# A change to a kernel

A Trainium2 kernel in Tile for eight cores. Each change is traced through the code before it is run; then its result is given, and at the end why.

## The inputs

From the reference program:

~~~python
D_MODEL = 1024
BATCH = 1
SEQ = 1024
DEPTH = 2
HEAD_DIM = 64
DIFF_HEADS = D_MODEL // (4 * HEAD_DIM)
FOX_HEADS = D_MODEL // (2 * HEAD_DIM)
DIFF_QK = DIFF_HEADS * 2 * HEAD_DIM
DIFF_V = DIFF_HEADS * 2 * HEAD_DIM
FOX_QK = FOX_HEADS * HEAD_DIM
FOX_V = FOX_HEADS * HEAD_DIM
ATTN_IN_SPLIT = (DIFF_QK, DIFF_QK, DIFF_V, FOX_QK, FOX_QK, FOX_V, FOX_HEADS)
ATTN_IN_WIDTH = sum(ATTN_IN_SPLIT)
ATTN_OUT_WIDTH = DIFF_V + FOX_V
Q_BLOCK = 128
FORGET_BIAS_INIT = 3.0
RNN_BLOCK_W = 128
RNN_WIDTH = (4 * D_MODEL // 3) // RNN_BLOCK_W * RNN_BLOCK_W
RNN_BLOCKS = RNN_WIDTH // RNN_BLOCK_W
CONV_WIDTH = 4
RG_C = 8.0
D_FF = 4 * D_MODEL
PLE_DIM = 256
N_ATTN_LAYERS = (DEPTH + 1) // 2
N_REC_LAYERS = DEPTH // 2
NORM_EPS = 1e-6
SUBLN_EPS = 1e-5
kernel_name = "hybrid_diff_fox_rglru_block"
~~~

## The kernel

This version passes the check below.

~~~python
import math
import numpy as np
import ml_dtypes
from concourse import mybir
import concourse.bass as bass
from concourse.libnrt import PhysicalAddress, get_dma_mask_from_physical, logical_to_physical_core_id
from concourse.kernels.custom_comms.operand import DstId, remote_transfer
BF = mybir.dt.bfloat16
F32 = mybir.dt.float32
ACT = mybir.ActivationFunctionType
ALU = mybir.AluOpType
AX = mybir.AxisListType
ET = mybir.EngineType
G8 = [list(range(8))]
NEG = -1.0e30
LAM0 = 0.8 - 0.6 * math.exp(0.0)
RING = 16
NENG = 8
def input_shard_spec():
    tok = ("core_a", "core_b", "hbm")
    return {"x": (None, tok, None), "p": (None, None, tok, None)}
def _phys(logical, node_id_4):
    return logical_to_physical_core_id(logical, node_id_4, trn_type="TRN2")
def _to_rank0(arm):
    rank = arm.logical % 8
    dst = _phys(arm.logical - rank, arm.node_id_4)
    free = get_dma_mask_from_physical(int(arm) % 128, dst)
    engines = [e for e in range(16) if free >> e & 1][:NENG]
    assert len(engines) == NENG, (arm, free)
    return rank, PhysicalAddress.from_phys(dst), sum(1 << e for e in engines)
def _tables():
    bf = ml_dtypes.bfloat16
    qi = np.arange(128)
    eye = np.eye(128, dtype=np.float32)
    maskN = np.where(qi[None, :] > qi[:, None], NEG, 0.0)
    cb = np.concatenate([eye, maskN, np.ones((128, 128))], axis=1).astype(bf)
    tri = (qi[:, None] <= qi[None, :]).astype(np.float32)
    cf = np.concatenate([tri, np.ones((128, 128)), eye], axis=1).astype(np.float32)
    pc = np.zeros((8, 128, 20), np.float32)
    aug = np.zeros((8, 12, 1024), np.float32)
    tpos = np.arange(1024)
    for r in range(8):
        pc[r, :, 0:8] = (np.arange(8) < r)[None, :]
        if r > 0:
            pc[r, :, 8 + r - 1] = 1.0
        pc[r, :, 16] = 1.0 if r == 0 else 0.0
        pc[r, :, 17] = 0.0 if r == 0 else 1.0
        sl = 2.0 ** (-8.0 * (r // 2 + 1) / 4)
        aug[r, 0:3] = 1.0
        aug[r, 3] = -sl * 128 * (tpos // 128)
        aug[r, 4] = -sl * (tpos % 128)
        aug[r, 6] = sl * 128 * (tpos // 128)
        aug[r, 7] = sl * (tpos % 128)
        aug[r, 9:12] = 1.0
    sel = np.zeros((10, 10, 128), np.float32)
    for n in range(10):
        sel[n, n] = 1.0
    return cb, cf, pc, aug.astype(bf), sel.reshape(10, 1280).astype(bf)
def kernel(tc, ins, outs):
    nc = tc.nc
    PS = bass.MemoryType.PSUM
    cb_np, cf_np, pc_np, aug_np, sel_np = _tables()
    t_cb = nc.inline_tensor(cb_np, name="cb_tab")
    t_cf = nc.inline_tensor(cf_np, name="cf_tab")
    t_pc = nc.inline_tensor(pc_np, name="pc_tab")
    t_aug = nc.inline_tensor(aug_np, name="aug_tab")
    t_sel = nc.inline_tensor(sel_np, name="sel_tab")
    pid = nc.sync.partition_id()
    with (
        tc.tile_pool(name="cst", bufs=1) as cst,
        tc.tile_pool(name="wst", bufs=RING) as wst,
        tc.tile_pool(name="psa", bufs=4, space=PS) as psa,
        tc.manual_schedule(engines={ET.PE, ET.Activation, ET.DVE, ET.Pool, ET.SP}),
    ):
        _body(tc, nc, ins, outs, cst, wst, psa, pid, t_cb, t_cf, t_pc, t_aug, t_sel)
def _body(tc, nc, ins, outs, cst, wst, psa, pid, t_cb, t_cf, t_pc, t_aug, t_sel):
    V_, S_, P_, T_ = nc.vector, nc.scalar, nc.gpsimd, nc.tensor
    dma = nc.sync.dma_start
    cnt = [0]
    def nm(s):
        cnt[0] += 1
        return f"{s}_{cnt[0]}"
    def pa(shape=(128, 512), dt=F32):
        return psa.tile(list(shape), dt, name=nm("pa"), tag="pa")
    def pb(dt=F32):
        return psb.tile([128, 1024], dt, name=nm("pb"), tag="pb")
    YS = [slice(0, 512), slice(512, 768), slice(768, 1024)]
    def ytiles():
        return [psf.tile([128, 512], F32, name=nm("y"), tag="y")[:, 0:sl.stop - sl.start] for sl in YS]
    def wtile(dt=BF):
        return wst.tile([128, 4096 if dt == BF else 2048], dt, name=nm("w"), tag="w")
    def load_rows(src, r0, nk):
        t = wtile()
        v = t[:, 0:nk * 1024].rearrange("p (k n) -> p k n", n=1024)
        s = src[r0:r0 + nk * 128, :].rearrange("(k p) n -> p k n", p=128)
        for k in range(nk):
            dma(out=v[:, k], in_=s[:, k])
        return v
    def load_cols(src, c0, n, then=None):
        t = wtile()
        v = t[:, 0:8 * n].rearrange("p (k n) -> p k n", n=n)
        s = src[:, c0:c0 + n].rearrange("(k p) n -> p k n", p=128)
        for k in range(0, 8, 2):
            dma(out=v[:, k:k + 2], in_=s[:, k:k + 2])
            if k == 2 and then is not None:
                then()
        return v
    def exchange(i, out, in_, **pat):
        inc = cc.remote_dma_broadcast_einops(out, in_, remote_sem=cc.sems[i], **pat)
        cc.wait_inc(cc.sems[i], inc, acquire=[out])
    gscr = cst.tile([128, 8], BF, name="gscr")
    gscr32 = cst.tile([128, 1], F32, name="gscr32")
    def gate_loads(i, src):
        dma(out=gscr[:, i:i + 1] if src.dtype == BF else gscr32[:], in_=src)
    def filler(n, rhs):
        ps = pa()
        for _ in range(n):
            T_.matmul(ps[:], ident, rhs, start=True, stop=True)
    sA = tc.tile_pool(name="sA", bufs=1)
    sa = sA.__enter__()
    evD = sa.tile([128, 8, 128], BF, name="evD")
    evF = sa.tile([128, 8, 64], BF, name="evF")
    evH = cst.tile([128, 8, 30], BF, name="evH")
    evC = cst.tile([128, 8, 20], F32, name="evC")
    xgt = [wtile(), wtile()]
    xg = [xgt[j // 2][:, (j % 2) * 2048:(j % 2 + 1) * 2048].rearrange("p (r f) -> p r f", r=8) for j in range(4)]
    ccm = tc.collective(replica_groups=G8, shared_outs=xg + [evD[:], evF[:], evH[:], evC[:]], sems=8)
    cc = ccm.__enter__()
    wqk = sa.tile([128, 8, 256], BF, name="wqk")
    wv = sa.tile([128, 8, 193], BF, name="wv")
    def wcols(c0):
        return ins["attn_w_in"][0, :, c0].rearrange("(k p) n -> p k n", p=128)
    xo = cst.tile([128, 1024], BF, name="xo")
    cb = cst.tile([128, 384], BF, name="cb")
    ident, mN, onesb = cb[:, 0:128], cb[:, 128:256], cb[:, 256:384]
    prow0 = sa.tile([8, 128], BF, name="prow0")
    dma(out=xo[:], in_=ins["x"][0, :, :])
    dma(out=cb[:], in_=t_cb[:, :])
    dma(out=prow0[:], in_=ins["ln_mix_pre"][0, :].rearrange("(k p) -> k p", p=128))
    dma(out=wqk[:, :, 0:64], in_=wcols(bass.ds(pid * 64, 64)))
    dma(out=wqk[:, :, 64:128], in_=wcols(bass.ds(pid * 64 + 1536, 64)))
    dma(out=wqk[:, :, 128:192], in_=wcols(bass.ds(pid * 64 + 512, 64)))
    dma(out=wqk[:, :, 192:256], in_=wcols(bass.ds(pid * 64 + 2048, 64)))
    qTd = sa.tile([70, 1024], BF, name="qTd")
    kTd = sa.tile([70, 1024], BF, name="kTd")
    qTf = sa.tile([70, 1024], BF, name="qTf")
    kTf = sa.tile([70, 1024], BF, name="kTf")
    dma(out=qTd[64:70, :], in_=t_aug[bass.ds(pid, 1), 0:6, :].rearrange("o r t -> (o r) t"))
    dma(out=kTd[64:70, :], in_=t_aug[bass.ds(pid, 1), 6:12, :].rearrange("o r t -> (o r) t"))
    gbc = cst.tile([128, 6, 1024], BF, name="gbc")
    for i, (n, l) in enumerate([("ple_norm", 0), ("ple_norm", 1), ("ln_mix_post", 0), ("ln_mlp_post", 0), ("ln_mix_post", 1), ("ln_mlp_post", 1)]):
        dma(out=gbc[0:1, i, :], in_=ins[n][l:l + 1, :])
    mineX = [sa.tile([128, 256], BF, name=f"mineX{j}") for j in range(4)]
    S_.preload_act_table_set("natural_log_exp_and_others")
    eps6 = cst.tile([128, 1], F32, name="eps6")
    V_.memset(eps6[:], 1e-6)
    tiny = cst.tile([128, 1], F32, name="tiny")
    V_.memset(tiny[:], 1e-30)
    mhalf = cst.tile([128, 8], F32, name="mhalf")
    V_.memset(mhalf[:], -0.5)
    zeros8 = cst.tile([128, 8], F32, name="zeros8")
    V_.memset(zeros8[:], 0.0)
    kc = sa.tile([128, 8, 70], BF, name="kc")
    qc = sa.tile([128, 8, 70], BF, name="qc")
    P_.memset(kc[:], 0.0)
    P_.memset(qc[:], 0.0)
    P_.memset(kc[:, :, 67:70], 1.0)
    P_.memset(qc[:, :, 64:67], 1.0)
    junk = sa.tile([128, 1024], BF, name="junk", tag="jk")
    ss = sa.tile([128, 2], F32, name="ss")
    rs = sa.tile([128, 1], F32, name="rs")
    V = sa.tile([128, 8, 193], BF, name="V")
    z18 = sa.tile([128, 18], F32, name="z18")
    g0 = sa.tile([128, 8], F32, name="g0")
    S_.activation(junk[:, 0:512], xo[:, 0:512], ACT.Square, scale=1.0 / 32, accum_out=ss[:, 0:1])
    V_.scalar_tensor_tensor(junk[:, 512:1024], xo[:, 512:1024], 1.0 / 1024, xo[:, 512:1024], op0=ALU.mult, op1=ALU.mult, accum_out=ss[:, 1:2])
    V_.scalar_tensor_tensor(rs[:], ss[:, 0:1], 1e-6, ss[:, 1:2], op0=ALU.add, op1=ALU.add)
    P_.tensor_tensor(rs[:], rs[:], mhalf[:, 0:1], ALU.pow)
    pp0 = pa((128, 8), BF)
    T_.transpose(pp0[:], prow0[:], cb[0:8, 0:8])
    V_.tensor_copy(g0[:], pp0[:])
    filler(4, xo[:, 0:512])
    rsh = sa.tile([128, 1], BF, name="rsh")
    rsl = sa.tile([128, 1], F32, name="rsl")
    dgh = sa.tile([128, 128], BF, name="dgh")
    dgl = sa.tile([128, 128], BF, name="dgl")
    V_.tensor_copy(rsh[:], rs[:])
    V_.tensor_scalar(dgh[:], ident, rs[:], None, op0=ALU.mult)
    V_.tensor_tensor(rsl[:], rs[:], rsh[:], ALU.subtract)
    V_.tensor_scalar(dgl[:], ident, rsl[:], None, op0=ALU.mult)
    for j in range(4):
        hp = pa((128, 256))
        for i in range(2):
            k = 2 * j + i
            T_.matmul(hp[:, i * 128:(i + 1) * 128], xo[:, k * 128:(k + 1) * 128], dgh[:], start=(i == 0), stop=False)
            T_.matmul(hp[:, i * 128:(i + 1) * 128], xo[:, k * 128:(k + 1) * 128], dgl[:], start=False, stop=(i == 1))
        for i in range(2):
            k = 2 * j + i
            if j % 2 == 0:
                V_.tensor_scalar(mineX[j][:, i * 128:(i + 1) * 128], hp[:, i * 128:(i + 1) * 128], g0[:, k:k + 1], None, op0=ALU.mult)
            else:
                S_.mul(mineX[j][:, i * 128:(i + 1) * 128], hp[:, i * 128:(i + 1) * 128], g0[:, k:k + 1])
        exchange(j, xg[j], mineX[j][:], repeat="R p f -> S p R f")
    filler(4, xo[:, 0:512])
    for i in range(6):
        P_.partition_broadcast(gbc[:, i, :], gbc[0:1, i, :])
    P_.tensor_scalar(ss[:], ss[:], 1.0, 0.0, op0=ALU.mult, op1=ALU.add)
    gate_loads(0, mineX[3][:, 0:1])
    dma(out=wv[:, :, 64:65], in_=wcols(bass.ds(pid + 3072, 1)))
    dma(out=wv[:, :, 0:64], in_=wcols(bass.ds(pid * 64 + 2560, 64)))
    dma(out=wv[:, :, 65:193], in_=wcols(bass.ds((pid // 2) * 128 + 1024, 128)))
    prow = sa.tile([128, 128], BF, name="prow")
    V_.memset(prow[:], 0.0)
    dma(out=prow[0:8, :], in_=ins["ln_mix_pre"][1, :].rearrange("(k p) -> k p", p=128))
    dma(out=prow[16:32, :], in_=ins["ln_mlp_pre"][:, :].rearrange("l (k p) -> (l k) p", p=128))
    dma(out=prow[32:72, :], in_=ins["rec_conv_w"][0, :, :].rearrange("t (k p) -> (t k) p", p=128))
    dma(out=prow[72:82, :], in_=ins["rec_a_param"][0:1, :].rearrange("o (k p) -> (o k) p", p=128))
    dma(out=prow[82:83, :], in_=ins["diff_subln"][0:1, :])
    dma(out=prow[83:93, :], in_=ins["rec_conv_b"][0:1, :].rearrange("o (k p) -> (o k) p", p=128))
    bfg = sa.tile([128, 1], BF, name="bfg")
    dma(out=bfg[:], in_=ins["attn_b_forget"][0:1, bass.ds(pid, 1)].to_broadcast([128, 1]))
    cf = cst.tile([128, 384], F32, name="cf")
    dma(out=cf[:], in_=t_cf[:, :])
    tri32, ones32, id32 = cf[:, 0:128], cf[:, 128:256], cf[:, 256:384]
    lqk = cst.tile([128, 4, 64], BF, name="lqk")
    for i, n in enumerate(["diff_lambda_q1", "diff_lambda_k1", "diff_lambda_q2", "diff_lambda_k2"]):
        dma(out=lqk[:, i, :], in_=ins[n][0:1, :].to_broadcast([128, 64]))
    wout = [load_rows(ins["attn_w_out"][0], 0, 4), load_rows(ins["attn_w_out"][0], 512, 4)]
    wproj = wtile()[:].rearrange("p (l k n) -> p l k n", l=2, k=2)
    for l in range(2):
        dma(out=wproj[:, l], in_=ins["ple_w_proj"][l, :, :].rearrange("(k p) n -> p k n", p=128))
    pl = cst.tile([128, 2, 256], BF, name="pl")
    dma(out=pl[:], in_=ins["p"][:, 0, :, :].rearrange("l t c -> t l c"))
    pcm = cst.tile([128, 20], F32, name="pcm")
    dma(out=pcm[:], in_=t_pc[bass.ds(pid, 1), :, :].rearrange("o p f -> (o p) f"))
    bias3 = cst.tile([128, 2, 128], BF, name="bias3")
    P_.memset(bias3[:], 0.0)
    for i, n in enumerate(["rec_bx", "rec_ba"]):
        dma(out=bias3[0:10, i, :], in_=ins[n][0, :].rearrange("(n p) -> n p", p=128))
    sel = cst.tile([128, 10, 128], BF, name="sel")
    P_.memset(sel[:], 0.0)
    dma(out=sel[0:10, :, :], in_=t_sel[:, :].rearrange("r (n t) -> r n t", n=10))
    qks = {}
    for qk in range(2):
        for half in range(2):
            qks[qk, half] = pa()
    for j in range(4):
        for qk in range(2):
            for i in range(2):
                for half in range(2):
                    T_.matmul(qks[qk, half][:].rearrange("p (r t) -> p r t", r=4), wqk[:, 2 * j + i, qk * 128:(qk + 1) * 128],
                              xg[j][:, half * 4:half * 4 + 4, i * 128:(i + 1) * 128], start=(j == 0 and i == 0), stop=(j == 3 and i == 1))
    def evac(eng, dst, qk, half, lo):
        o, i = dst[0:64, half * 512:half * 512 + 512], qks[qk, half][lo:lo + 64, :]
        if eng is S_:
            S_.mul(o, i, 0.125 if qk == 0 else 1.0)
        else:
            V_.tensor_scalar(o, i, 0.125 if qk == 0 else 1.0, None, op0=ALU.mult)
    sP = tc.tile_pool(name="sP", bufs=3)
    sp = sP.__enter__()
    psB = tc.tile_pool(name="psb", bufs=2, space=bass.MemoryType.PSUM)
    psb = psB.__enter__()
    zp = pb()
    def z_mm(j):
        for i in range(2):
            for tb in range(8):
                T_.matmul(zp[:, tb:tb + 1], xg[j][:, tb, i * 128:(i + 1) * 128], wv[:, 2 * j + i, 64:65],
                          start=(j == 0 and i == 0 and tb == 0), stop=(j == 3 and i == 1 and tb == 7))
    evac(V_, qTd, 0, 1, 0)
    evac(S_, qTd, 0, 0, 0)
    evac(V_, kTd, 1, 0, 0)
    evac(S_, kTd, 1, 1, 0)
    evac(V_, qTf, 0, 0, 64)
    evac(S_, kTf, 1, 0, 64)
    evac(V_, qTf, 0, 1, 64)
    evac(S_, kTf, 1, 1, 64)
    z_mm(0)
    z_mm(1)
    def v_x(tb):
        ps = pa()
        for k in range(8):
            T_.matmul(ps[:, 0:193], xg[k // 2][:, tb, (k % 2) * 128:(k % 2 + 1) * 128], wv[:, k, :], start=(k == 0), stop=(k == 7))
        S_.copy(V[:, tb, :], ps[:, 0:193])
        P_.memset(V[:, tb, 64:65], 1.0)
    pcol = cst.tile([128, 128], F32, name="pcol")
    g_mix1 = pcol[:, 0:8]
    g_mlp = [pcol[:, 16:24], pcol[:, 24:32]]
    bf32 = sa.tile([128, 1], F32, name="bf32")
    e18 = sa.tile([128, 18], F32, name="e18")
    def pcol_prep():
        pp = pa((128, 128), BF)
        T_.transpose(pp[:], prow[:], ident)
        V_.tensor_copy(pcol[:], pp[:])
        V_.tensor_copy(bf32[:], bfg[:])
    def fox_prep0():
        V_.tensor_scalar(z18[:, 0:8], zp[:, 0:8], bf32[:], None, op0=ALU.add)
        V_.tensor_copy(z18[:, 8:18], pcol[:, 72:82])
    def fox_ln():
        S_.activation(e18[:], z18[:], ACT.Abs)
        S_.activation(e18[:], e18[:], ACT.Exp, scale=-1.0)
        S_.activation(e18[:], e18[:], ACT.Ln, bias=1.0)
    lf = sa.tile([128, 18], F32, name="lf")
    ex = sa.tile([128, 8], F32, name="ex")
    cc32 = sa.tile([128, 8], F32, name="cc32")
    ls4 = cst.tile([128, 10], F32, name="ls4")
    def fox_prep1():
        V_.scalar_tensor_tensor(lf[:], z18[:], 0.0, e18[:], op0=ALU.min, op1=ALU.subtract)
        V_.tensor_scalar(ls4[:], lf[:, 8:18], 4.0, None, op0=ALU.mult)
        V_.memset(ex[:, 0:1], 0.0)
        V_.tensor_tensor_scan(ex[:, 1:8], lf[:, 0:7], zeros8[:, 0:7], 0.0, op0=ALU.add, op1=ALU.add)
        cps = pa((128, 8), F32)
        T_.matmul(cps[:], tri32, lf[:, 0:8], start=True, stop=False)
        T_.matmul(cps[:], ones32, ex[:], start=False, stop=True)
        return cps
    def fox_prep2(cps):
        V_.tensor_copy(cc32[:], cps[:])
        for i in range(3):
            P_.tensor_copy(qc[:, :, 67 + i], cc32[:])
            P_.tensor_scalar(kc[:, :, 64 + i], qc[:, :, 67 + i], -1.0, None, op0=ALU.mult)
            if i < 2:
                P_.tensor_tensor(cc32[:], cc32[:], qc[:, :, 67 + i], ALU.subtract)
    def fox_prep3(cols, dst, copy):
        rp = pa((128, 1024), BF)
        for b in range(8):
            T_.transpose(rp[0:70, b * 128:(b + 1) * 128], cols[:, b, :], ident)
        copy(dst[64:70, :], rp[64:70, :])
    mineD = sa.tile([128, 8, 128], BF, name="mineD")
    mineF = sa.tile([128, 8, 64], BF, name="mineF")
    db = sa.tile([128, 4, 128], BF, name="db")
    oT = sa.tile([128, 8, 128], BF, name="oT")
    blocks = [(0, i) for i in (7, 6, 0, 5, 1, 4, 2, 3)] + [(1, i) for i in range(7, -1, -1)]
    st = {}
    def a_nat(b):
        m, i = blocks[b]
        qT, kT = ((qTd, kTd), (qTf, kTf))[m]
        w = (i + 1) * 128
        q = qT[0:70, i * 128:(i + 1) * 128]
        sn = pb()
        for c in range(0, w, 512):
            e = min(c + 512, w)
            T_.matmul(sn[:, c:e], q, kT[0:70, c:e], start=True, stop=(e != w))
        T_.matmul(sn[:, w - 128:w], ident, mN, start=False, stop=True)
        nmx = sp.tile([128, 1], F32, name=nm("nmx"), tag="nmx")
        V_.tensor_reduce(nmx[:], sn[:, 0:w], axis=AX.X, op=ALU.max, negate=True)
        pN = sp.tile([128, 1024], BF, name=nm("pN"), tag="pN")
        S_.activation(pN[:, 0:w], sn[:, 0:w], ACT.Exp, bias=nmx[:])
        st[b] = (w, pN)
    def a_tr(b):
        w, pN = st[b]
        tT = pa((128, 1024), BF)
        for c in range(0, w, 128):
            T_.transpose(tT[:, c:c + 128], pN[:, c:c + 128], ident)
        pT = sp.tile([128, 1024], BF, name=nm("pT"), tag="pT", bufs=3)
        V_.tensor_copy(pT[:, 0:w], tT[:, 0:w])
        st[b] = (w, pT)
    def a_pv(b):
        m, i = blocks[b]
        w, pT = st.pop(b)
        c0, vw, sc, oc, mine = ((64, 129, 0, 1, mineD), (0, 65, 64, 0, mineF))[m]
        o = pa((128, 256), F32)
        for j in range(i + 1):
            T_.matmul(o[:, 0:vw], pT[:, j * 128:(j + 1) * 128], V[:, j, c0:c0 + vw], start=(j == 0), stop=(j == i))
        rc = sp.tile([128, 1], F32, name=nm("rc"), tag="rc")
        V_.reciprocal(rc[:], o[:, sc:sc + 1])
        S_.mul(mine[:, i, :], o[:, oc:oc + vw - 1], rc[:])
    nlam = cst.tile([128, 1], F32, name="nlam")
    sg8 = cst.tile([128, 1], F32, name="sg8")
    lt = sa.tile([128, 2, 64], F32, name="lt")
    lsum = sa.tile([128, 2], F32, name="lsum")
    def lam_prep(part):
        if part == 0:
            P_.tensor_tensor(lt[:], lqk[:, 0:4:2, :], lqk[:, 1:4:2, :], ALU.mult)
            P_.tensor_scalar(sg8[:], pcol[:, 82:83], 1.0 - LAM0, 0.0, op0=ALU.mult, op1=ALU.add)
        elif part == 1:
            V_.tensor_reduce(lsum[:], lt[:], axis=AX.X, op=ALU.add)
            S_.activation(lsum[:], lsum[:], ACT.Exp)
        else:
            V_.scalar_tensor_tensor(nlam[:], lsum[:, 1:2], -LAM0, lsum[:, 0:1], op0=ALU.add, op1=ALU.subtract)
    d32 = sa.tile([128, 4, 128], F32, name="d32")
    dsq = sa.tile([128, 4, 128], F32, name="dsq")
    dss = sa.tile([128, 4], F32, name="dss")
    def combine1():
        evv = evD[:].rearrange("p (h m) f -> p h m f", m=2)
        P_.tensor_scalar(d32[:], evv[:, :, 1, :], nlam[:], 0.0, op0=ALU.mult, op1=ALU.add)
        P_.tensor_tensor(d32[:], d32[:], evv[:, :, 0, :], ALU.add)
        P_.tensor_tensor(dsq[:], d32[:], d32[:], ALU.mult)
    def combine2():
        V_.tensor_reduce(dss[:], dsq[:], axis=AX.X, op=ALU.add)
        V_.tensor_scalar(dss[:], dss[:], 1.0 / 128, 1e-5, op0=ALU.mult, op1=ALU.add)
        P_.tensor_tensor(dss[:], dss[:], mhalf[:, 0:4], ALU.pow)
    def combine3():
        V_.tensor_tensor(db[:], d32[:], dss[:].unsqueeze(2).to_broadcast([128, 4, 128]), ALU.mult)
    cps = None
    pre0 = {}
    def load_mlp(l, c):
        return load_cols(ins["mlp_w_up"][l], c * 512, 512), load_rows(ins["mlp_w_down"][l], c * 512, 4)
    pre0[0] = load_mlp(0, 0)
    pre0[1] = load_mlp(0, 1)
    for s in range(19):
        if s == 0:
            pcol_prep()
        if s < 16:
            a_nat(s)
        if s == 0:
            z_mm(2)
            z_mm(3)
            fox_prep0()
        for tb in range(3 * s, min(3 * s + 3, 8)):
            v_x(tb)
        if s == 1:
            fox_ln()
        if s == 2:
            cps = fox_prep1()
        if s == 3:
            fox_prep2(cps)
        if s == 5:
            fox_prep3(kc, kTf, V_.tensor_copy)
        if s == 6:
            fox_prep3(qc, qTf, S_.copy)
        if 2 <= s <= 17:
            a_tr(s - 2)
        if s >= 3:
            a_pv(s - 3)
        if s in (4, 8, 9):
            lam_prep((4, 8, 9).index(s))
        if s == 10:
            exchange(4, evD[:], mineD[:], rearrange="R P S F -> S P R F")
            gate_loads(1, evD[:, 7, 0:1])
            combine1()
    def f_exchange():
        exchange(5, evF[:], mineF[:], rearrange="R P S F -> S P R F")
        gate_loads(2, evF[:, 7, 0:1])
    wu2 = load_cols(ins["mlp_w_up"][0], 1024, 512, then=f_exchange)
    pre0[2] = (wu2, load_rows(ins["mlp_w_down"][0], 1024, 4))
    psB.__exit__(None, None, None)
    psF = tc.tile_pool(name="psf", bufs=4, space=bass.MemoryType.PSUM)
    psf = psF.__enter__()
    ehs = {}
    def ple_a(l, pool):
        tp = pa((128, 256), BF)
        for k in range(2):
            T_.transpose(tp[:, k * 128:(k + 1) * 128], pl[:, l, k * 128:(k + 1) * 128], ident)
        pT2 = pool.tile([128, 256], BF, name=nm("plT"))
        V_.tensor_copy(pT2[:], tp[:])
        return pT2
    def ple_b(l, pool, pT2):
        ej = pool.tile([128, 1024], BF, name=nm("ej"), tag="jk")
        es = pool.tile([128, 2], F32, name=nm("es"))
        eps = [pa(), pa()]
        for hf in range(2):
            sl = slice(hf * 512, (hf + 1) * 512)
            for k in range(2):
                T_.matmul(eps[hf][:], pT2[:, k * 128:(k + 1) * 128], wproj[:, l, k, sl], start=(k == 0), stop=(k == 1))
            S_.activation(ej[:, sl], eps[hf][:], ACT.Square, scale=1.0 / 32, accum_out=es[:, hf:hf + 1])
        return eps, es
    def ple_c(l, eps, es):
        er = cst.tile([128, 1024], BF, name=nm("er"))
        r1 = cst.tile([128, 1], F32, name=nm("er1"))
        for hf in range(2):
            sl = slice(hf * 512, (hf + 1) * 512)
            V_.tensor_tensor(er[:, sl], eps[hf][:], gbc[:, l, sl], ALU.mult)
        V_.scalar_tensor_tensor(r1[:], es[:, 0:1], eps6[:], es[:, 1:2], op0=ALU.add, op1=ALU.add)
        P_.tensor_tensor(r1[:], r1[:], mhalf[:, 0:1], ALU.pow)
        ehs[l] = (er, r1)
    def ple_scale(l):
        er, r1 = ehs[l]
        V_.tensor_scalar(er[:], er[:], r1[:], 0.5, op0=ALU.mult, op1=ALU.mult)
    combine2()
    pT0 = ple_a(0, sa)
    combine3()
    filler(3, wout[0][:, 0, 0:512])
    tpf = pa((128, 512), BF)
    for k in range(4):
        T_.transpose(tpf[:, k * 128:(k + 1) * 128], evF[:, 2 * k:2 * k + 2, :].rearrange("p a b -> p (a b)"), ident)
    S_.copy(oT[:, 4:8, :], tpf[:].rearrange("p (k t) -> p k t", k=4))
    ep0 = ple_b(0, sa, pT0)
    m = ytiles()
    def out_half(hf, first):
        for y, sl in zip(m, YS):
            for k in range(4):
                T_.matmul(y, oT[:, 4 * hf + k, :], wout[hf][:, k, sl], start=(first and k == 0), stop=(not first and k == 3))
    out_half(1, True)
    tpd = pa((128, 512), BF)
    for k in range(4):
        T_.transpose(tpd[:, k * 128:(k + 1) * 128], db[:, k, :], ident)
    V_.tensor_scalar(oT[:, 0:4, :], tpd[:].rearrange("p (k t) -> p k t", k=4), sg8[:], None, op0=ALU.mult)
    out_half(0, False)
    ple_c(0, *ep0)
    sP.__exit__(None, None, None)
    sA.__exit__(None, None, None)
    sB = tc.tile_pool(name="sB", bufs=1)
    sb = sB.__enter__()
    class H:
        pass
    def evac_T(hT, tp, q, gain):
        dst = hT[:, 2 * q:2 * q + 2, :]
        src = tp[:].rearrange("p (k t) -> p k t", k=2)
        if gain is None:
            if q % 2 == 0:
                V_.tensor_copy(dst, src)
            else:
                S_.copy(dst, src)
        elif q % 2 == 0:
            V_.tensor_tensor(dst, src, gain[:, 2 * q:2 * q + 2].unsqueeze(2).to_broadcast([128, 2, 128]), ALU.mult)
        else:
            for k in range(2):
                S_.mul(hT[:, 2 * q + k, :], tp[:, k * 128:(k + 1) * 128], gain[:, 2 * q + k:2 * q + k + 1])
    def tr_q(hb, q):
        tp = pa((128, 256), BF)
        for k in range(2):
            kk = 2 * q + k
            T_.transpose(tp[:, k * 128:(k + 1) * 128], hb[:, kk * 128:(kk + 1) * 128], ident)
        return tp
    def post_norm(y, g, h, hb, epst, gain, warm=0, keep=True):
        hp = [pa(), pa()]
        for k in range(8):
            T_.matmul(hp[k // 4][:, (k % 4) * 128:(k % 4 + 1) * 128], hb[:, k * 128:(k + 1) * 128], ident, start=(k % 4 == 0), stop=False)
        s3 = sb.tile([128, 3], F32, name=nm("s3"))
        r = sb.tile([128, 2], F32, name=nm("r"))
        jk = sb.tile([128, 1024], BF, name=nm("jk"), tag="jk")
        yg = sb.tile([128, 1024], BF, name=nm("yg"), tag="yg", bufs=2)
        def sq(i):
            S_.activation(jk[:, YS[i]], y[i], ACT.Square, scale=1.0 / 32, accum_out=s3[:, i:i + 1])
        def ym(i):
            V_.tensor_tensor(yg[:, YS[i]], y[i], g[:, YS[i]], ALU.mult)
        sq(0)
        ym(1)
        sq(1)
        ym(0)
        sq(2)
        V_.scalar_tensor_tensor(r[:, 0:1], s3[:, 0:1], epst, s3[:, 1:2], op0=ALU.add, op1=ALU.add)
        V_.tensor_tensor(r[:, 1:2], r[:, 0:1], s3[:, 2:3], ALU.add)
        P_.tensor_tensor(r[:, 1:2], r[:, 1:2], mhalf[:, 0:1], ALU.pow)
        ym(2)
        dr = sb.tile([128, 128], BF, name=nm("dr"), tag="dr", bufs=2)
        V_.tensor_scalar(dr[:], ident, r[:, 1:2], None, op0=ALU.mult)
        if warm:
            filler(warm, hb[:, 0:512])
        hT = sb.tile([128, 8, 128], BF, name=nm("hT"), tag="hT", bufs=2)
        for k in range(8):
            T_.matmul(hp[k // 4][:, (k % 4) * 128:(k % 4 + 1) * 128], yg[:, k * 128:(k + 1) * 128], dr[:], start=False, stop=(k % 4 == 3))
        for i in range(2):
            src = hp[0][:, i * 256:(i + 1) * 256].rearrange("p (k t) -> p k t", k=2)
            if gain is None:
                V_.tensor_copy(hT[:, 2 * i:2 * i + 2, :], src)
            else:
                V_.tensor_tensor(hT[:, 2 * i:2 * i + 2, :], src, gain[:, 2 * i:2 * i + 2].unsqueeze(2).to_broadcast([128, 2, 128]), ALU.mult)
        if gain is None:
            for i in range(2):
                S_.copy(hT[:, 4 + 2 * i:6 + 2 * i, :], hp[1][:, i * 256:(i + 1) * 256].rearrange("p (k t) -> p k t", k=2))
        else:
            for k in range(4):
                S_.mul(hT[:, 4 + k, :], hp[1][:, k * 128:(k + 1) * 128], gain[:, 4 + k:5 + k])
        hn = sb.tile([128, 1024], F32, name=nm("h"), tag="h", bufs=2)
        V_.scalar_tensor_tensor(hn[:], yg[:], r[:, 1:2], h[:], op0=ALU.mult, op1=ALU.add)
        if not keep:
            return None, hT, hn
        hbn = sb.tile([128, 1024], BF, name=nm("hb"), tag="hb", bufs=2)
        S_.copy(hbn[:], hn[:])
        return hbn, hT, hn
    def meansq(hb):
        v = sb.tile([128, 1], F32, name=nm("v"))
        jk = sb.tile([128, 1024], BF, name=nm("jk"), tag="jk")
        S_.activation(jk[:], hb[:], ACT.Square, scale=1.0 / 32, accum_out=v[:])
        V_.tensor_scalar(v[:], v[:], 1e-6, None, op0=ALU.add)
        return v
    def mlp(hb, hT, l, side, pre):
        f = ytiles()
        epsv = sb.tile([128, 1], F32, name=nm("epsv"))
        acts = {}
        def down(c, i):
            a, wd = acts[c]
            for j in range(4):
                T_.matmul(f[i], a[:, j * 128:(j + 1) * 128], wd[:, j, YS[i]], start=(c == 0 and j == 0), stop=(c == 7 and j == 3))
        for c in range(8):
            wu, wd = pre[c] if c in pre else load_mlp(l, c)
            a = sb.tile([128, 512], BF, name=nm("a"), tag="act", bufs=3)
            u = pa()
            for i in range(32):
                j, k = (i % 4, i // 4) if c == 0 else (i // 8, i % 8)
                T_.matmul(u[:, j * 128:(j + 1) * 128], wu[:, k, j * 128:(j + 1) * 128], hT[:, k, :], start=(i == 0), stop=(i == 31))
            r = sb.tile([128, 512], F32, name=nm("r"), tag="relu", bufs=2)
            S_.activation(r[:], u[:], ACT.Relu)
            V_.scalar_tensor_tensor(a[:], u[:], 0.0, r[:], op0=ALU.max, op1=ALU.mult)
            acts[c] = (a, wd)
            if c == 1:
                v = meansq(hb)
                V_.scalar_tensor_tensor(epsv[:], v[:], 1e-6, v[:], op0=ALU.mult, op1=ALU.mult)
            if 1 <= c <= 6:
                for i in range(3):
                    down(c - 1, i)
            side(c)
        for i in range(3):
            down(6, i)
            down(7, i)
        return f, epsv
    def ple(hT, he, l, cols, done, last=False):
        wg = [load_rows(ins["ple_w_gate"][l], 0, 4), load_rows(ins["ple_w_gate"][l], 512, 4)]
        t = sb.tile([128, 1280], F32, name=nm("t"), tag="he")[:, 0:1024]
        ob = sb.tile([128, 1024], BF, name=nm("hb"), tag="hb", bufs=2)
        hn = sb.tile([128, 1024], F32, name=nm("h"), tag="h", bufs=2)
        for q, sl in enumerate(cols):
            z = pa((128, sl.stop - sl.start), F32)
            for k in range(8):
                T_.matmul(z[:], hT[:, k, :], wg[k // 4][:, k % 4, sl], start=(k == 0), stop=(k == 7))
            S_.activation(t[:, sl], z[:], ACT.Tanh, scale=0.5)
            V_.tensor_tensor(t[:, sl], t[:, sl], ehs[l][0][:, sl], ALU.mult)
            V_.tensor_tensor(ob[:, sl], t[:, sl], he[:, sl], ALU.add)
            done(q, sl, ob)
        if last:
            return ob, None
        V_.tensor_tensor(hn[:], t[:], he[:], ALU.add)
        return ob, hn
    h1b, h1T, h1 = post_norm(m, gbc[:, 2, :], xo, xo, eps6[:], g_mlp[0], warm=5)
    diagw = wtile()[:].rearrange("p (i t) -> p i t", t=128)
    diagw2 = sb.tile([128, 8, 128], BF, name="diagw2")
    def dgw(i):
        return diagw[:, i, :] if i < 32 else diagw2[:, i - 32, :]
    warm = sb.tile([128, 1], F32, name="warm")
    W3 = sb.tile([128, 10, 3, 3], F32, name="W3")
    P_.memset(W3[:], 0.0)
    for i in range(3):
        for j in range(i, 3):
            P_.tensor_copy(W3[:, :, i, j], pcol[:, 32 + (j - i) * 10:42 + (j - i) * 10])
    p1 = {}
    def side0(c):
        if c == 0:
            ple_scale(0)
        if c == 6:
            S_.activation(warm[:], eps6[:], ACT.Tanh)
        if c == 3:
            p1["a"] = ple_a(1, sb)
        if c == 4:
            p1["b"] = ple_b(1, sb, p1["a"])
            ple_c(1, *p1["b"])
        if c == 5:
            ple_scale(1)
        for i in range(c * 5, c * 5 + 5):
            V_.tensor_scalar(dgw(i), ident, pcol[:, 32 + i:33 + i], None, op0=ALU.mult)
    def add_e(h, l):
        he = sb.tile([128, 1280], F32, name=nm("he"), tag="he", bufs=1)[:, 0:1024]
        V_.tensor_tensor(he[:], h[:], ehs[l][0][:], ALU.add)
        return he
    hes = {}
    def side0b(c):
        side0(c)
        if c == 2:
            hes[0] = add_e(h1, 0)
    f0, ev0 = mlp(h1b, h1T, 0, side0b, pre0)
    _, h2T, he0 = post_norm(f0, gbc[:, 3, :], hes[0], h1b, ev0[:], None, warm=3, keep=False)
    hT3 = sb.tile([128, 8, 128], BF, name="hT3", tag="hT", bufs=2)
    v4 = sb.tile([128, 4], F32, name="v4")
    rtp = {}
    def done0(q, sl, ob):
        if q >= 1:
            p0 = (q - 1) * 256
            S_.activation(jk3[:, p0:p0 + 256], ob[:, p0:p0 + 256], ACT.Square, scale=1.0 / 32, accum_out=v4[:, q - 1:q])
            rtp[q - 1] = tr_q(ob, q - 1)
            evac_T(hT3, rtp[q - 1], q - 1, g_mix1)
    jk3 = sb.tile([128, 1024], BF, name="jk3", tag="jk")
    h3b, h3 = ple(h2T, he0, 0, [slice(q * 256, (q + 1) * 256) for q in range(4)], done0)
    done0(4, None, h3b)
    rst = sb.tile([128, 1], F32, name="rst")
    V_.tensor_reduce(rst[:], v4[:], axis=AX.X, op=ALU.add)
    V_.tensor_scalar(rst[:], rst[:], 1e-6, None, op0=ALU.add)
    P_.tensor_tensor(rst[:], rst[:], mhalf[:, 0:1], ALU.pow)
    dg = sb.tile([128, 128], F32, name="dg")
    V_.tensor_scalar(dg[:], id32, rst[:], None, op0=ALU.mult)
    rb = sb.tile([128, 128], F32, name="rb")
    grp = [(0, 4), (4, 4), (8, 2)]
    w_in = ins["rec_w_in"][0]
    xr = sb.tile([128, 10, 131], BF, name="xr")
    P_.memset(xr[:, :, 0:3], 0.0)
    def rec_mm(c0, n0, nn, wu=None):
        if wu is None:
            wu = load_cols(w_in, c0 + n0 * 128, nn * 128)
        u = pa()
        order = [(j, k) for j in range(nn) for k in range(8)] if c0 + n0 != 1280 else [(j, k) for k in range(8) for j in range(nn)]
        for i, (j, k) in enumerate(order):
            T_.matmul(u[:, j * 128:(j + 1) * 128], wu[:, k, j * 128:(j + 1) * 128], hT3[:, k, :], start=(i == 0), stop=(i == len(order) - 1))
        return u[:, 0:nn * 128].rearrange("p (n t) -> p n t", n=nn)
    def rbv(nn):
        return rb[:].unsqueeze(1).to_broadcast([128, nn, 128])
    us = [rec_mm(1280, *grp[0])]
    rbp = pa((128, 128), F32)
    T_.matmul(rbp[:], ones32, dg[:], start=True, stop=True)
    V_.tensor_copy(rb[:], rbp[:])
    for i, (n0, nn) in enumerate(grp):
        u = us[0] if i == 0 else rec_mm(1280, n0, nn)
        V_.tensor_tensor(xr[:, n0:n0 + nn, 3:131], u, rbv(nn), ALU.mult)
    mineH = sb.tile([128, 30], BF, name="mineH")
    V_.tensor_copy(mineH[:].rearrange("p (n t) -> p n t", t=3), xr[:, :, 128:131])
    wgx = wtile()[:, 0:2560].rearrange("p (g n j) -> p g n j", g=2, n=10)
    dma(out=wgx[:, 0], in_=ins["rec_wx"][0].rearrange("n i j -> i n j"))
    dma(out=wgx[:, 1], in_=ins["rec_wa"][0].rearrange("n i j -> i n j"))
    wys = [load_cols(w_in, n0 * 128, nn * 128) for (n0, nn) in grp]
    exchange(6, evH[:], mineH[:], repeat="R p f -> S p R f")
    gate_loads(3, evH[:, 7, 0:1])
    wro = [load_rows(ins["rec_w_out"][0], 0, 4), load_rows(ins["rec_w_out"][0], 512, 4), load_rows(ins["rec_w_out"][0], 1024, 2)]
    pre1 = {0: load_mlp(1, 0)}
    f5 = lambda: wtile(F32)[:, 0:1280].rearrange("p (n t) -> p n t", n=10)
    yz, tx, la, tl, aD = f5(), f5(), f5(), f5(), f5()
    wu1 = load_cols(ins["mlp_w_up"][1], 512, 512)
    ygel = sb.tile([128, 10, 128], BF, name="ygel")
    S_.activation(warm[:], eps6[:], ACT.Exp)
    yev = sb.tile([128, 1280], F32, name="yev", tag="he")[:].rearrange("p (n t) -> p n t", n=10)
    def ymm(i):
        return rec_mm(0, *grp[i], wys[i])
    def ybranch(i, u):
        n0, nn = grp[i]
        V_.tensor_tensor(yev[:, n0:n0 + nn, :], u, rbv(nn), ALU.mult)
    xc = sb.tile([128, 10, 128], BF, name="xc")
    cu = []
    for (n0, nn) in grp:
        u = pa()
        for j in range(nn):
            n = n0 + j
            o = u[:, j * 128:(j + 1) * 128]
            for t in range(4):
                T_.matmul(o, dgw(t * 10 + n), xr[:, n, t:t + 128], start=(t == 0), stop=(t == 3))
        cu.append(u[:, 0:nn * 128].rearrange("p (n t) -> p n t", n=nn))
        V_.tensor_tensor(xc[:, n0:n0 + nn, :], cu[-1], pcol[:, 83 + n0:83 + n0 + nn].unsqueeze(2).to_broadcast([128, nn, 128]), ALU.add)
    hsel = sb.tile([128, 30, 8], F32, name="hsel")
    halo = sb.tile([128, 10, 3], F32, name="halo")
    hw = sb.tile([128, 10, 3, 3], F32, name="hw")
    corr = sb.tile([128, 10, 3], F32, name="corr")
    V_.tensor_tensor(hsel[:], evH[:].rearrange("p r f -> p f r"), pcm[:, 8:16].unsqueeze(1).to_broadcast([128, 30, 8]), ALU.mult)
    V_.tensor_reduce(halo[:], hsel[:].rearrange("p (n t) r -> p n t r", t=3), axis=AX.X, op=ALU.add)
    V_.tensor_tensor(hw[:], halo[:].unsqueeze(2).to_broadcast([128, 10, 3, 3]), W3[:], ALU.mult)
    V_.tensor_reduce(corr[:], hw[:], axis=AX.X, op=ALU.add)
    V_.tensor_tensor(corr[:], corr[:], pcol[:, 83:93].unsqueeze(2).to_broadcast([128, 10, 3]), ALU.add)
    for i, (n0, nn) in enumerate(grp):
        V_.tensor_tensor(xc[:, n0:n0 + nn, 0:3], cu[i][:, :, 0:3], corr[:, n0:n0 + nn, :], ALU.add)
    mineC = sb.tile([128, 20], F32, name="mineC")
    a0 = sb.tile([128, 10], F32, name="a0")
    sla = sb.tile([128, 10], F32, name="sla")
    gp = {}
    def gate_bias(gi, i):
        n0, nn = grp[i]
        gp[gi, i] = psf.tile([128, 512], F32, name=nm("y"), tag="y") if gi == 1 else pa()
        T_.matmul(gp[gi, i][:, 0:nn * 128], bias3[:, gi, :], sel[:, n0:n0 + nn, :].rearrange("p n t -> p (n t)"), start=True, stop=False)
    def gate(gi, i):
        n0, nn = grp[i]
        u = gp[gi, i]
        for j in range(nn):
            T_.matmul(u[:, j * 128:(j + 1) * 128], wgx[:, gi, n0 + j, :], xc[:, n0 + j, :], start=False, stop=(j == nn - 1))
        return u[:, 0:nn * 128].rearrange("p (n t) -> p n t", n=nn)
    gs = [slice(n0, n0 + nn) for (n0, nn) in grp]
    def flat(t, sl):
        return t[:, sl, :].rearrange("p n t -> p (n t)")
    def stage1(i):
        sl, nn = gs[i], grp[i][1]
        uv = gate(1, i)
        S_.activation(la[:, sl, :], uv, ACT.Tanh, scale=0.5)
        V_.scalar_tensor_tensor(la[:, sl, :], la[:, sl, :], 1.0, ls4[:, sl].unsqueeze(2).to_broadcast([128, nn, 128]), op0=ALU.add, op1=ALU.mult)
    def stage2(i):
        sl = gs[i]
        S_.activation(aD[:, sl, :], la[:, sl, :], ACT.Exp)
        S_.activation(tl[:, sl, :], la[:, sl, :], ACT.Tanh)
        P_.tensor_tensor(yz[:, sl, :], aD[:, sl, :], aD[:, sl, :], ALU.mult)
        P_.tensor_copy(a0[:, sl], aD[:, sl, 0])
        P_.memset(aD[:, sl, 0:1], 0.0)
    def stage3(i):
        sl = gs[i]
        V_.scalar_tensor_tensor(tl[:, sl, :], yz[:, sl, :], 1.0, tl[:, sl, :], op0=ALU.add, op1=ALU.mult)
    def stage4(i):
        sl = gs[i]
        gate_bias(0, i)
        uv = gate(0, i)
        S_.activation(tx[:, sl, :], uv, ACT.Tanh, scale=0.5)
    def stage5(i):
        sl = gs[i]
        V_.scalar_tensor_tensor(tx[:, sl, :], tx[:, sl, :], 1.0, xc[:, sl, :], op0=ALU.add, op1=ALU.mult)
    def suml(i):
        sl = gs[i]
        V_.tensor_reduce(sla[:, sl], la[:, sl, :], axis=AX.X, op=ALU.add)
    def first(i):
        sl = gs[i]
        P_.tensor_tensor(tl[:, sl, 0], tl[:, sl, 0], pcm[:, 17:18].to_broadcast([128, sl.stop - sl.start]), ALU.mult)
        P_.tensor_tensor(tl[:, sl, 0], tl[:, sl, 0], pcm[:, 16:17].to_broadcast([128, sl.stop - sl.start]), ALU.subtract)
    for i in range(3):
        gate_bias(1, i)
    ybranch(0, ymm(0))
    stage1(0)
    stage1(1)
    stage2(0)
    suml(0)
    stage1(2)
    suml(1)
    stage2(1)
    stage3(0)
    first(0)
    suml(2)
    stage2(2)
    stage4(0)
    stage4(1)
    stage4(2)
    S_.activation(mineC[:, 0:10], sla[:], ACT.Exp)
    P_.tensor_tensor(mineC[:, 0:10], mineC[:, 0:10], pcm[:, 17:18].to_broadcast([128, 10]), ALU.mult)
    stage3(1)
    first(1)
    stage5(0)
    stage3(2)
    first(2)
    stage5(1)
    stage5(2)
    yu = {i: ymm(i) for i in (1, 2)}
    hl = yz
    for sl in gs:
        S_.activation(tl[:, sl, :], tl[:, sl, :], ACT.Sqrt, scale=-0.25, bias=tiny[:])
    S_.activation(warm[:], eps6[:], ACT.Gelu_apprx_tanh)
    for i, sl in enumerate(gs):
        n0, nn = grp[i]
        (V_ if i == 0 else P_).tensor_tensor(tx[:, sl, :], tx[:, sl, :], tl[:, sl, :], ALU.mult)
        V_.tensor_tensor_scan(flat(hl, sl), flat(aD, sl), flat(tx, sl), 0.0, op0=ALU.mult, op1=ALU.add)
    V_.tensor_copy(mineC[:, 10:20], hl[:, :, 127])
    exchange(7, evC[:], mineC[:], repeat="R p f -> S p R f")
    gate_loads(4, evC[:, 7, 0:1])
    pre1[1] = (wu1, load_rows(ins["mlp_w_down"][1], 512, 4))
    ybranch(1, yu[1])
    ybranch(2, yu[2])
    for sl in gs:
        S_.activation(ygel[:, sl, :], yev[:, sl, :], ACT.Gelu_apprx_tanh)
    filler(8, ygel[:, 0:4, :].rearrange("p n t -> p (n t)"))
    filler(6, ygel[:, 4:8, :].rearrange("p n t -> p (n t)"))
    hy = sb.tile([128, 10, 128], BF, name="hy")
    cAH = sb.tile([128, 20, 8], F32, name="cAH")
    car = sb.tile([128, 80], F32, name="car")
    csel = sb.tile([128, 10, 8], F32, name="csel")
    cx = sb.tile([128, 10], F32, name="cx")
    P_.tensor_tensor(csel[:], pcm[:, 8:16].unsqueeze(1).to_broadcast([128, 10, 8]), a0[:].unsqueeze(2).to_broadcast([128, 10, 8]), ALU.mult)
    V_.tensor_copy(cAH[:], evC[:].rearrange("p r n -> p n r"))
    V_.tensor_tensor_scan(car[:], cAH[:, 0:10, :].rearrange("p n r -> p (n r)"), cAH[:, 10:20, :].rearrange("p n r -> p (n r)"), 0.0, op0=ALU.mult, op1=ALU.add)
    V_.tensor_tensor(csel[:], car[:].rearrange("p (n r) -> p n r", r=8), csel[:], ALU.mult)
    V_.tensor_reduce(cx[:], csel[:], axis=AX.X, op=ALU.add)
    ccm.__exit__(None, None, None)
    m2 = ytiles()
    def rout(n, i):
        T_.matmul(m2[i], hy[:, n, :], wro[n // 4][:, n % 4, YS[i]], start=(n == 0), stop=(n == 9))
    V_.tensor_tensor(tx[:, :, 0], tx[:, :, 0], cx[:], ALU.add)
    for g, sl in enumerate(gs):
        n0, nn = grp[g]
        V_.tensor_tensor_scan(flat(hl, sl), flat(aD, sl), flat(tx, sl), 0.0, op0=ALU.mult, op1=ALU.add)
        V_.tensor_tensor(hy[:, sl, :], hl[:, sl, :], ygel[:, sl, :], ALU.mult)
        if g < 2:
            for n in range(n0, n0 + nn):
                for i in range(3):
                    rout(n, i)
    for i in range(3):
        for n in range(8, 10):
            rout(n, i)
    h4b, h4T, h4 = post_norm(m2, gbc[:, 4, :], h3, h3b, eps6[:], g_mlp[1], warm=5)
    evO = []
    OS = [slice(q * 256, (q + 1) * 256) for q in range(4)]
    def side1(c):
        if c == 2:
            hes[1] = add_e(h4, 1)
        if c in (5, 6):
            for q in range(2):
                w = OS[len(evO)].stop - OS[len(evO)].start
                evO.append(wtile()[:, 0:8 * w].rearrange("p (r f) -> p r f", r=8))
                P_.memset(evO[-1], 0.0)
    f1, ev1 = mlp(h4b, h4T, 1, side1, pre1)
    narm = 128 if all(_phys(c, 0) == _phys(c, 1) for c in range(128)) else 512
    with tc.collective(replica_groups=G8, shared_outs=evO, sems=4) as cc:
        _, h5T, he1 = post_norm(f1, gbc[:, 5, :], hes[1], h4b, ev1[:], None, warm=3, keep=False)
        ob, _ = ple(h5T, he1, 1, OS, lambda q, sl, ob: None, last=True)
        for arm in tc.SwitchCoreId([ET.Pool], n=narm):
            rank, pa0, engines = _to_rank0(arm)
            if rank == 0:
                cc.wait_entry_barrier(synchronizes=evO)
                for q in range(4):
                    cc.wait_inc(cc.sems[q], 7 * NENG, acquire=[evO[q]])
            else:
                for q, sl in enumerate(OS):
                    cc.remote_dma_fused([remote_transfer(dst_ids=[DstId(rid=pa0.rid, pnc=pa0.pnc)], dma_engine_mask=engines,
                                                         remote_sem=cc.sems[q].sem, src=ob[:, sl], dst=evO[q][:, rank, :])])
        with tc.If(pid == 0):
            for q, sl in enumerate(OS):
                dma(out=outs[0][0, 128:1024, sl].rearrange("(r p) f -> p r f", p=128), in_=evO[q][:, 1:8, :])
                if q % 2 == 0:
                    dma(out=outs[0][0, 0:128, q * 256:q * 256 + 512], in_=ob[:, q * 256:q * 256 + 512])
    sB.__exit__(None, None, None)
    psF.__exit__(None, None, None)
~~~

## The check

Each version is built for the chip and then run in the instruction-level simulator with its race detector on. The run must end, and the outputs must be finite and agree with the reference within bounds. A version can fail by a data race, a semaphore race, a deadlock, NaN or inf, wrong values, a read of memory that it has not written, or a refusal by the build. The simulator fills memory that was never written with NaN and refuses most reads of bytes that still belong to an earlier tile. Tile gives a tile its slot at its first write; tiles of one tag take their slots in the order in which the code first writes them, while other ready work may be reordered; a deadlock over slots is found when the kernel is built.

## Change 1, to the kernel above

~~~diff
--- before.py
+++ after.py
@@ -101,9 +101,9 @@
         v = t[:, 0:8 * n].rearrange("p (k n) -> p k n", n=n)
         s = src[:, c0:c0 + n].rearrange("(k p) n -> p k n", p=128)
         for k in range(0, 8, 2):
+            if k == 4 and then is not None:
+                then()
             dma(out=v[:, k:k + 2], in_=s[:, k:k + 2])
-            if k == 2 and then is not None:
-                then()
         return v
     def exchange(i, out, in_, **pat):
         inc = cc.remote_dma_broadcast_einops(out, in_, remote_sem=cc.sems[i], **pat)
@@ -396,6 +396,7 @@
         return load_cols(ins["mlp_w_up"][l], c * 512, 512), load_rows(ins["mlp_w_down"][l], c * 512, 4)
     pre0[0] = load_mlp(0, 0)
     pre0[1] = load_mlp(0, 1)
+    wu2 = load_cols(ins["mlp_w_up"][0], 1024, 512)
     for s in range(19):
         if s == 0:
             pcol_prep()
@@ -426,12 +427,12 @@
         if s == 10:
             exchange(4, evD[:], mineD[:], rearrange="R P S F -> S P R F")
             gate_loads(1, evD[:, 7, 0:1])
+            pre0[2] = (wu2, load_rows(ins["mlp_w_down"][0], 1024, 4))
             combine1()
     def f_exchange():
         exchange(5, evF[:], mineF[:], rearrange="R P S F -> S P R F")
         gate_loads(2, evF[:, 7, 0:1])
-    wu2 = load_cols(ins["mlp_w_up"][0], 1024, 512, then=f_exchange)
-    pre0[2] = (wu2, load_rows(ins["mlp_w_down"][0], 1024, 4))
+    f_exchange()
     psB.__exit__(None, None, None)
     psF = tc.tile_pool(name="psf", bufs=4, space=bass.MemoryType.PSUM)
     psf = psF.__enter__()
@@ -552,9 +553,12 @@
             for k in range(4):
                 S_.mul(hT[:, 4 + k, :], hp[1][:, k * 128:(k + 1) * 128], gain[:, 4 + k:5 + k])
         hn = sb.tile([128, 1024], F32, name=nm("h"), tag="h", bufs=2)
-        V_.scalar_tensor_tensor(hn[:], yg[:], r[:, 1:2], h[:], op0=ALU.mult, op1=ALU.add)
+        def part(sl):
+            V_.scalar_tensor_tensor(hn[:, sl], yg[:, sl], r[:, 1:2], h[:, sl], op0=ALU.mult, op1=ALU.add)
+            return hn[:, sl]
         if not keep:
-            return None, hT, hn
+            return None, hT, part
+        part(slice(0, 1024))
         hbn = sb.tile([128, 1024], BF, name=nm("hb"), tag="hb", bufs=2)
         S_.copy(hbn[:], hn[:])
         return hbn, hT, hn
@@ -596,20 +600,24 @@
         return f, epsv
     def ple(hT, he, l, cols, done, last=False):
         wg = [load_rows(ins["ple_w_gate"][l], 0, 4), load_rows(ins["ple_w_gate"][l], 512, 4)]
-        t = sb.tile([128, 1280], F32, name=nm("t"), tag="he")[:, 0:1024]
         ob = sb.tile([128, 1024], BF, name=nm("hb"), tag="hb", bufs=2)
         hn = sb.tile([128, 1024], F32, name=nm("h"), tag="h", bufs=2)
+        hs = {0: he(cols[0])}
         for q, sl in enumerate(cols):
             z = pa((128, sl.stop - sl.start), F32)
             for k in range(8):
                 T_.matmul(z[:], hT[:, k, :], wg[k // 4][:, k % 4, sl], start=(k == 0), stop=(k == 7))
-            S_.activation(t[:, sl], z[:], ACT.Tanh, scale=0.5)
-            V_.tensor_tensor(t[:, sl], t[:, sl], ehs[l][0][:, sl], ALU.mult)
-            V_.tensor_tensor(ob[:, sl], t[:, sl], he[:, sl], ALU.add)
+            t = sb.tile([128, 512], F32, name=nm("t"), tag="relu", bufs=2)[:, 0:sl.stop - sl.start]
+            S_.activation(t, z[:], ACT.Tanh, scale=0.5)
+            V_.tensor_tensor(t, t, ehs[l][0][:, sl], ALU.mult)
+            V_.tensor_tensor(ob[:, sl], t, hs[q], ALU.add)
             done(q, sl, ob)
+            if not last:
+                V_.tensor_tensor(hn[:, sl], t, hs[q], ALU.add)
+            if q + 1 < len(cols):
+                hs[q + 1] = he(cols[q + 1])
         if last:
             return ob, None
-        V_.tensor_tensor(hn[:], t[:], he[:], ALU.add)
         return ob, hn
     h1b, h1T, h1 = post_norm(m, gbc[:, 2, :], xo, xo, eps6[:], g_mlp[0], warm=5)
     diagw = wtile()[:].rearrange("p (i t) -> p i t", t=128)
@@ -694,13 +702,13 @@
     dma(out=wgx[:, 0], in_=ins["rec_wx"][0].rearrange("n i j -> i n j"))
     dma(out=wgx[:, 1], in_=ins["rec_wa"][0].rearrange("n i j -> i n j"))
     wys = [load_cols(w_in, n0 * 128, nn * 128) for (n0, nn) in grp]
+    wro = [load_rows(ins["rec_w_out"][0], 0, 4)]
     exchange(6, evH[:], mineH[:], repeat="R p f -> S p R f")
     gate_loads(3, evH[:, 7, 0:1])
-    wro = [load_rows(ins["rec_w_out"][0], 0, 4), load_rows(ins["rec_w_out"][0], 512, 4), load_rows(ins["rec_w_out"][0], 1024, 2)]
+    wro += [load_rows(ins["rec_w_out"][0], 512, 4), load_rows(ins["rec_w_out"][0], 1024, 2)]
     pre1 = {0: load_mlp(1, 0)}
     f5 = lambda: wtile(F32)[:, 0:1280].rearrange("p (n t) -> p n t", n=10)
     yz, tx, la, tl, aD = f5(), f5(), f5(), f5(), f5()
-    wu1 = load_cols(ins["mlp_w_up"][1], 512, 512)
     ygel = sb.tile([128, 10, 128], BF, name="ygel")
     S_.activation(warm[:], eps6[:], ACT.Exp)
     yev = sb.tile([128, 1280], F32, name="yev", tag="he")[:].rearrange("p (n t) -> p n t", n=10)
@@ -814,8 +822,10 @@
         (V_ if i == 0 else P_).tensor_tensor(tx[:, sl, :], tx[:, sl, :], tl[:, sl, :], ALU.mult)
         V_.tensor_tensor_scan(flat(hl, sl), flat(aD, sl), flat(tx, sl), 0.0, op0=ALU.mult, op1=ALU.add)
     V_.tensor_copy(mineC[:, 10:20], hl[:, :, 127])
-    exchange(7, evC[:], mineC[:], repeat="R p f -> S p R f")
-    gate_loads(4, evC[:, 7, 0:1])
+    def c_exchange():
+        exchange(7, evC[:], mineC[:], repeat="R p f -> S p R f")
+        gate_loads(4, evC[:, 7, 0:1])
+    wu1 = load_cols(ins["mlp_w_up"][1], 512, 512, then=c_exchange)
     pre1[1] = (wu1, load_rows(ins["mlp_w_down"][1], 512, 4))
     ybranch(1, yu[1])
     ybranch(2, yu[2])
~~~

### Trace

1. Hunks in order.
   - (a) `load_cols`: `then()` moves from after the k=2 DMA to before the k=4 DMA.
   - (b) `wu2` is loaded before the attention loop (tag "w").
   - (c) `pre0[2]` with its `load_rows` moves to s == 10, behind `gate_loads(1, ...)`. `f_exchange()` is called plainly after the loop.
   - (d) `post_norm` computes `hn` by slices through `part`, and returns `part` when `keep` is false.
   - (e) `ple` calls `he(...)` per slice, takes `t` from tag "relu" instead of "he", and writes `hn` by slices.
   - (f) `wro[0]` is loaded before exchange 6.
   - (g) `wu1` moves from before the recurrence to after the scans, with `c_exchange` called inside its load (tag "w", `sems[7]`, `evC`).

2. Hunk (a). k takes 0, 2, 4, 6. Old order: DMA 0, DMA 2, then, DMA 4, DMA 6. New order: DMA 0, DMA 2, then, DMA 4, DMA 6. The sequence is identical, and with `then=None` nothing is called.

3. Hunks (b) and (c): is the "w" order disturbed? By first write: `xgt` 0 and 1, `wout` 2 and 3, `wproj` 4, `pre0[0]` 5 and 6, `pre0[1]` 7 and 8, `wu2` 9, its down tile 10. Before the change `wu2` was also 9 and the down tile 10. All are below 16, so neither waits for a slot. `diagw`, first written in `side0(0)`, is 11 as before.

4. Could the s == 10 load block something the exchange needs? On SP the sequence is gate 1 (waits for `evD`), four down-tile DMAs, then gate 2. Arrival of `evD` needs only every core's `mineD`, whose last write is `a_pv(7)` at s = 10. That needs q/k/V work and not `wu2`. `combine1` runs on Pool and reads `evD`, not the weights. `mineF` comes from `a_pv(8..15)`, independent of these DMAs. `pre0[2]` is set before `mlp(..., pre0)`, and `wu2` exists by s = 10. No cycle appears.

5. Exchange 5 keeps `cc.sems[5]`, and `wait_inc` still follows its own send inside `exchange`. `gate_loads(2, ...)` still writes `gscr[:, 2:3]`. No semaphore gains a second incrementer.

6. Hunk (d): are `part`'s inputs still live when it runs late? It reads `yg`, `r[:, 1:2]` and `h`.
   - `yg` has two slots: the first `post_norm` is tile 1, `f0` tile 2, `m2` tile 3, `f1` tile 4. Tile 3 replaces tile 1, so tile 2 is untouched during `ple`.
   - `r` is captured from the call and was written before `dr`.
   - For `f0`, `h` is `hes[0]`, tag "he", bufs=1. Formerly `t` in `ple` took that slot next. Now the next writer is `yev`, in `ybranch(0, ...)`, after the last `he(cols[3])`. The same holds for `hes[1]`, after which nothing takes the tag.

7. Tag "h", two slots. First writes: `h1`, the `f0` `hn` (now at `he(cols[0])`), ple's `hn` (`h3`), the `m2` `hn` (`h4`), the `f1` `hn`. Does `h3`, the third, find a slot? `h1` was last read by `add_e(h1, 0)` at c = 2 of the MLP, so yes. `h4` takes the `f0` slot, whose last reader is the q=3 addition in `ple`. The `f1` tile takes `h3`'s slot, last read in `post_norm(m2, ...)`. In the last `ple`, `hn` is never written, so it needs no slot.

8. Hunk (e), layer 0, slices of 256.
   - Before q=0: `hs[0] = he(0:256)` on Vector.
   - q=0: tanh into `t`, multiply by `ehs[0][0]`, `ob` = t + `hs[0]`, `done`, `hn[:, 0:256]` = t + `hs[0]`, then `hs[1]`.
   - q=2: `t` takes the slot of the q=0 tile, whose last reader is the q=0 `hn` add, earlier on Vector. The tanh waits only for that.
   - q=3: `hn[:, 768:1024]` is written, and no `hs[4]` is made.

   All four slices of both `hn` tiles are written before being read; `h3` is complete for `post_norm(m2, h3, h3b)`. Shape: `t` is [128, 512] cut to 256, matching `z` and the slices. Tag "relu" keeps its [128, 512] F32 shape, so no space grows.

9. Can the changed Vector order lock with `done0`? At q=1 `evac_T` waits for transposes of `ob[:, 0:256]`, written at q=0. `done0(4, ...)` needs `ob` q=3, already issued. The `relu` release for q=2 needs the q=0 `hn` add, which precedes everything of q=1. No later instruction is awaited. Values: `hs[q]` is the same `yg*r + h`, and t + `hs` equals the old t + `he`. The operands sit in SBUF at start partition 0, so the Trainium skill's hazard of two Vector inputs in different quadrants does not apply.

10. Hunk (f). "w" numbers on: c=3..7 are 12 to 21, gate weights 22 and 23, `rec_mm` 24 to 26, `wgx` 27, `wys` 28 to 30, `wro` 31 to 33, `pre1[0]` 34 and 35. `wro[0]` stays 31. Even if `wgx` had to wait for `diagw`, the conv matmuls reading `diagw` need `xr`, not `evH` or any later load. Exchange 6 sends `mineH`, copied from `xr`, whose weights 24 to 26 are loaded on SP, ahead of it in the code. No loop.

11. Hunk (g). Formerly `wu1` was 36, then `la`, `aD`, `tl`, `yz`, `tx` 37 to 41, and its down tile 42. Now the five are 36 to 40, `wu1` 41 and the down tile 42. Could `wu1`'s first DMA wait for a tile read only after exchange 7? At `wu1` the tiles with readers still to come are `wro` (3), `pre1[0]` (2) and the five recurrence tiles: 10. `wys` were read by `ymm(1)` and `ymm(2)` earlier, `wgx` by the gates before `mineC`, and `diagw` by the conv. With `wu1` and its partner that makes 12 of 16; even two slots held for `xgt` leave room. The five compute tiles each come one place earlier than before.

12. The exchange in that load: `mineC[:, 10:20]` is written just above the definition and `mineC[:, 0:10]` earlier. `evC` is read later, at `cAH`, before `ccm.__exit__`. `gate_loads(4, ...)` writes `gscr32` in F32 as `evC` requires. DMAs 4 and 6 of `wu1` write other columns of the tile. `pre1[1]` is assigned after it and used in `mlp(h4b, ...)`.

13. Weighing. Weight order, slot reuse and values all close. The riskiest new access is `part`'s late read of `hes[0]` and `yg`. It closes because `t` now comes from `tag="relu"` and the next "he" writer, `yev`, comes after the last slice. Second is the `wu1` slot wait ahead of exchange 7, closed by the count of 12 of 16. The forecast is that the version passes.

Verdict before the run: it passes the check (chance of passing: 90 in 100).

### Result

The version passed the check.

## Why change 1 passed

A near version deadlocked:

~~~text
concourse.bass_interp.DeadlockException: Deadlock detected!
Tile t_235_1681 (needed by I-1694, InstActivation from kernel.py::611) is waiting for a slot of tag 'he' of pool 'sB' (bufs=1); all of that tag's slots are held by he_189_1268.
If the tiles on a line above must be live at the same time, raise bufs= for their tag or give some of them another tag.
Core 0, ins I-1695, InstTensorTensor from kernel.py::612 deadlocked waiting for instruction I-1694, InstActivation from kernel.py::611 to complete in instruction I-1695
Core 0, ins I-1696, InstTensorTensor from kernel.py::613 deadlocked waiting for instruction I-1695, InstTensorTensor from kernel.py::612 to complete in instruction I-1696
[cut]
~~~

From that version to this one:

~~~diff
--- before.py
+++ after.py
@@ -601,5 +601,4 @@
     def ple(hT, he, l, cols, done, last=False):
         wg = [load_rows(ins["ple_w_gate"][l], 0, 4), load_rows(ins["ple_w_gate"][l], 512, 4)]
-        t = sb.tile([128, 1280], F32, name=nm("t"), tag="he")[:, 0:1024]
         ob = sb.tile([128, 1024], BF, name=nm("hb"), tag="hb", bufs=2)
         hn = sb.tile([128, 1024], F32, name=nm("h"), tag="h", bufs=2)
@@ -609,10 +608,11 @@
             for k in range(8):
                 T_.matmul(z[:], hT[:, k, :], wg[k // 4][:, k % 4, sl], start=(k == 0), stop=(k == 7))
-            S_.activation(t[:, sl], z[:], ACT.Tanh, scale=0.5)
-            V_.tensor_tensor(t[:, sl], t[:, sl], ehs[l][0][:, sl], ALU.mult)
-            V_.tensor_tensor(ob[:, sl], t[:, sl], hs[q], ALU.add)
+            t = sb.tile([128, 512], F32, name=nm("t"), tag="relu", bufs=2)[:, 0:sl.stop - sl.start]
+            S_.activation(t, z[:], ACT.Tanh, scale=0.5)
+            V_.tensor_tensor(t, t, ehs[l][0][:, sl], ALU.mult)
+            V_.tensor_tensor(ob[:, sl], t, hs[q], ALU.add)
             done(q, sl, ob)
             if not last:
-                V_.tensor_tensor(hn[:, sl], t[:, sl], hs[q], ALU.add)
+                V_.tensor_tensor(hn[:, sl], t, hs[q], ALU.add)
             if q + 1 < len(cols):
                 hs[q + 1] = he(cols[q + 1])
~~~

The easiest place to break is the one-slot tag "he". `hes[0]` now stays live inside `ple` until `he(cols[3])` at the end of q=2, because `part` reads `h[:, sl]` one slice at a time and `hs[q + 1] = he(cols[q + 1])` comes after each slice's work.

The near version still drew `t` from `tag="he"`. Its message says that `t_235_1681`, needed by activation I-1694, waits for a slot held by `he_189_1268`. That is `hes[0]`: only `add_e` names a tile "he", and the counter in `nm` goes from 189 to 235 between its first call and the `t` of the first `ple`. I-1695 waits for I-1694, and I-1696 for I-1695. They fit the multiply by `ehs[l][0]` and the write of `ob`. The remaining reads of `hes[0]` stand behind them in Vector's written order, so the holder could not be released. That is a deadlock over slots found at build; no program reaches a chip.

This version draws `t` from `tag="relu", bufs=2`. At q=2 it needs only the slot of q=0's tile, last read by the `hn` add already issued. The next writer in "he" is `yev`, in `ybranch(0, ymm(0))`, after the last slice.

The rule, from the message and the check's text: a tile's first write waits until a slot of its tag is free, so with one slot no remaining reader of the holder may have to wait behind that write.

The trace in hindsight. The forecast was right. Steps 6 and 8 decided it: the next "he" writer is `yev`, and `t` reuses a "relu" slot already read out.

Step 11 is false in "the five recurrence tiles: 10", and so is the "12 of 16" drawn from it there and in step 13. After the scans and the copy into `mineC[:, 10:20]`, `la` and `tl` have no reader left; only `aD`, `tx` and `yz` (as `hl`) do. That makes 3 + 2 + 3 = 8, 10 with `wu1` and its partner, and 12 with the two `xgt` slots. The conclusion stands.

The pass settles that the moved loads and exchanges do not deadlock in this build.

To carry over. When a full-tile operation is split into slices computed later, check that no tile of the same one-slot tag is first written while the sliced operand still has reads to come.
